# A change to a kernel

A Trainium2 kernel in raw Bass. Each change is traced through the code before it is run; then its result is given, and at the end why.

## The inputs

From the reference program:

~~~python
D_MODEL = 1024
BATCH = 1
SEQ = 256
DEPTH = 2
GRID_W = 64
CTX_LEN = 256
EPS = 1e-6
ROPE_BASE = 10000.0
QBLK = 128
HEAD_DIM = 64
SWA_HEADS = 4
SWA_KV_HEADS = 2
WINDOW = 128
DIFF_HEADS = 4
DIFF_QK_DIM = 32
DIFF_V_DIM = 64
MLA_HEADS = 4
MLA_Q_RANK = 192
MLA_KV_RANK = 128
MLA_NOPE = 64
MLA_ROPE = 32
MLA_V = 64
GDN_HEADS = 4
GDN_DK = 64
GDN_DV = 64
GDN_CONV = 5
GDN_CHUNK = 64
GDN_QKV = 2 * GDN_HEADS * GDN_DK + GDN_HEADS * GDN_DV
N_EXPERTS = 64
N_GROUPS = 8
TOPK_GROUPS = 4
TOP_K = 6
EXPERT_FF = 256
SHARED_FF = 256
ROUTED_SCALE = 2.5
MOE_BLOCK = 128
IN_SPLITS = (
    SWA_HEADS * HEAD_DIM,
    SWA_KV_HEADS * HEAD_DIM,
    SWA_KV_HEADS * HEAD_DIM,
    DIFF_HEADS * 2 * DIFF_QK_DIM,
    DIFF_HEADS * 2 * DIFF_QK_DIM,
    DIFF_HEADS * DIFF_V_DIM,
    MLA_Q_RANK,
    MLA_KV_RANK,
    MLA_ROPE,
    GDN_QKV,
    GDN_HEADS * GDN_DV,
    GDN_HEADS,
    GDN_HEADS,
    GDN_HEADS,
    GDN_HEADS,
)
IN_WIDTH = sum(IN_SPLITS)
~~~

The reference program's inputs, by name, type and shape:

~~~text
x: float32 [1, 256, 1024]
c: float32 [1, 1024]
ctx: float32 [1, 256, 1024]
c_ctx: float32 [1024]
w_ada: float32 [2, 1024, 6144]
b_ada: float32 [2, 6144]
norm1_g: float32 [2, 1024]
norm2_g: float32 [2, 1024]
w_in: float32 [2, 1024, 2672]
w_out: float32 [2, 1024, 1024]
swa_sinks: float32 [2, 4]
diff_lq1: float32 [2, 32]
diff_lk1: float32 [2, 32]
diff_lq2: float32 [2, 32]
diff_lk2: float32 [2, 32]
diff_norm_g: float32 [2, 64]
mla_q_norm_g: float32 [2, 192]
mla_kv_norm_g: float32 [2, 128]
mla_w_uq: float32 [2, 192, 384]
mla_w_ukv: float32 [2, 128, 512]
gdn_conv_w: float32 [2, 5, 768]
gdn_a_log_f: float32 [2, 4]
gdn_a_log_b: float32 [2, 4]
gdn_dt_bias_f: float32 [2, 4]
gdn_dt_bias_b: float32 [2, 4]
gdn_norm_g: float32 [2, 64]
moe_w_router: float32 [2, 1024, 64]
moe_bias: float32 [2, 64]
moe_w_gate: float32 [2, 64, 1024, 256]
moe_w_up: float32 [2, 64, 1024, 256]
moe_w_down: float32 [2, 64, 256, 1024]
shared_w_gate: float32 [2, 1024, 256]
shared_w_up: float32 [2, 1024, 256]
shared_w_down: float32 [2, 256, 1024]
final_norm_g: float32 [1024]
~~~

## The kernel

This version passes the check below. Parts that the changes do not touch are left out, as marked.

~~~python
from contextlib import ExitStack
import math
import numpy as np
import concourse.bass as bass
from concourse import mybir
from concourse.alu_op_type import AluOpType as ALU
ACT = mybir.ActivationFunctionType
AX = mybir.AxisListType
F32 = mybir.dt.float32
I32 = mybir.dt.int32
P = 128
D, KD = 1024, 1024 // P
SEQ = 256
T, NT, NLAT = 512, 4, 2
# ... lines 15 to 41 left out
    assert [count[k] for k in 'WPL'] == [FULL[1], MIDDLE // 2, LIGHT // 4]
# ... lines 43 to 126 left out
class Steps:
# ... lines 128 to 137 left out
    def done(self, engine, step, layer, *at, by=1):
        name = self.name(engine, step, layer)
        self.count[name] = self.count.get(name, 0) + by
        key = (engine, step, layer, *at)
        assert key not in self.seen, key
        self.seen[key] = self.count[name]
        return self.sem(name), by
    def after(self, engine, step, layer, *at):
        name = self.name(engine, step, layer)
        value = self.known[(engine, step, layer, *at)] if self.known else 1
        return self.sem(name), value
LATE = [(0, j, h) for j in range(3, 8) for h in range(2)] + [(1, j, h) for j in range(8) for h in range(2)]
# ... lines 150 to 165 left out
def build(nc, io, out, known):
    with ExitStack() as ctx:
        st = Steps(nc, ctx, known)
        done, after = st.done, st.after
# ... lines 170 to 179 left out
        h_t = sb('h_t', KD * T)
# ... lines 181 to 189 left out
        ARENA = 21296
        arena = sb('arena', ARENA)
        bank = [ctx.enter_context(nc.psum_tensor(f'bank{b}', [P, 512], F32)) for b in range(8)]
        def C(name):
            return cst[:, CO[name][0]:CO[name][1]]
        def area(at, *dims, parts=P, dt=None):
            n = int(np.prod(dims))
            assert at + n <= ARENA, (at, n)
            v = arena[0:parts, at:at + n]
            if dt is not None:
                v = v.bitcast(dt)
            if len(dims) == 2:
                v = v.rearrange("p (a b) -> p a b", b=dims[1])
            if len(dims) == 3:
                v = v.rearrange("p (a b c) -> p a b c", b=dims[1], c=dims[2])
            return v, at + n
        ident, ones = C('ident'), C('ones')
# ... lines 207 to 214 left out
        DZ, at = area(0, NT, 272)
        GP, at_gdn = area(at, 6, 520)
        x_rows, _ = area(at_gdn, NT, D)
        AV, at = area(at_gdn, NT, 128)
        BV, at = area(at, NT, 256)
# ... lines 220 to 229 left out
        QAT, at = area(at_qa, 2, T)
        KAT, at = area(at, T)
        RW, _ = area(at + T, 2, 768)
        DQT, at = area(at, 2, T)
# ... lines 234 to 236 left out
        DKT, at = area(at, 2, T)
        CV, _ = area(at, 6, T)
        PX = [PX3[:, q] for q in range(3)] + [area(at + 512, 512)[0]] + [ring[:, 2 * SLOT + 2048 + 512 * q:2 * SLOT + 2560 + 512 * q] for q in range(4)]
        CQT, at = area(at, 2, T, parts=96)
        CKT, at = area(at, T)
        KV, at = area(at, NT, 512)
        at_kf = at
        KF, at = area(at_kf, NT * 4, 96)
# ... lines 245 to 250 left out
        SM, at = area(at, 512)
        NEGM, at = area(at, NT, 16)
        SUMS, at = area(at, NT, 16)
        RINV, at = area(at, NT, 16)
        ESINK, at = area(at, NT, 4)
        SST, at = area(at, NT, 4)
        GT, _ = area(NT * 272, NT, 768)
        at = at_gdn + 6 * T
        GQ, at = area(at, NT, 512, parts=64)
        GK, at = area(at, NT, 512, parts=64)
        at_w = at + 8 * NT * 8
        GA, at = area(ARENA - 256, NT, 8)
        GG, at = area(at, NT, 8)
        GB, at = area(at, NT, 8)
        GC, at = area(at, NT, 8)
        GN, at = area(at, NT, 8)
        GW, _ = area(at, NT * 8)
        GD, at = area(at, NT, 8)
        EG, at = area(at, NT, 8)
        EKD, at = area(at, NT, 8)
# ... lines 271 to 285 left out
        WK, at = area(0, NT, 6)
        WS, at = area(at, NT)
        VT, at = (arena[0:NE, at:at + T], at + T)
        LST, at = (arena[0:NE, at:at + T], at + T)
        LEFT, at = area(at, 1)
        COLS = NE * (T // CAP + 1)
        KEYS, at = area(at, NE, parts=NE)
        PERM, at = area(at, NE, parts=NE)
        RANKC, at = area(at, 8, parts=NE)
        MASK, at = area(at, NT, NE)
        EID, at = area(at, NE, parts=1, dt=I32)
        TOKF = arena[:, at + 160:at + 160 + N_SETS + 2 * NE]
        CODI, at = (arena[:, at:at + COLS].bitcast(I32), at + COLS)
        TOKI, at = (arena[:, at:at + COLS].bitcast(I32), at + COLS)
        cix, at = (arena[:, at:at + 3].bitcast(I32), at + 3)
        tix, at = (arena[:, at:at + 3].bitcast(I32), at + 3)
        at_sh = at
        HR, _ = area(at_sh, NT, D)
        xg, at = area(at, 3, D)
        SH1, _ = area(at + 2 * T, 2, T)
        SH2, _ = area(at + 4 * T, 2, T)
        xgT, at = area(at, 2, D)
        sg, at = area(at, 2, FF)
        hh, at = area(at, 2, FF)
        hhT, at = area(at, 2, FF)
        extra_at, fifth_at = ARENA - SLOT, ARENA - 2 * SLOT
        assert at <= fifth_at, (at, fifth_at)
        rstd2_s, at = area(fifth_at, T)
        rstd2_t, at = area(at, T)
        LG, at = area(at, NT, 64)
        CH, at = area(at, NT, 64)
        TOP8, at = area(at, NT * 8, 8)
        GSC, at = area(at, NT, 8)
        GT8, at = area(at, NT, 8)
        GIX, at = area(at, NT, 8, dt=I32)
        GIF, at = area(at, NT, 8)
        GMK, at = area(at, NT, 8)
        OHG, at = area(at, NT * 4, 8)
        E8, at = area(at, NT, 8)
        EIX, at = area(at, NT, 8, dt=I32)
        EIF, at = area(at, NT, 8)
        OH, at = area(at, NT * 6, 64)
        OH2, at = area(at, NT * 6, 64)
        VC, at = area(at, NT, 64)
        SCORES, at = area(at, T)
        SHIFT, at = area(at, 2)
        assert at <= extra_at, (at, extra_at)
        NSQ = arena[:, ARENA - KD * T:ARENA].rearrange("p (c t) -> p c t", t=T)
        SQ = arena[:, ARENA - 4 * D:ARENA].rearrange("p (i n) -> p i n", n=D)
# ... lines 335 to 341 stand in the diff
        TOK_MORE = bc[0][:, SEQ:SEQ + 1]
# ... lines 343 to 349 stand in the diff
            return ring[:, q * SLOT:(q + 1) * SLOT]
        def chunk(l, kind, j=0):
            return slot(SLOT_OF[l, kind, j])
# ... lines 353 to 365 left out
        def expert_views(v):
            gu = v[:, 0:2 * KD * FF].rearrange("p (g k n) -> p g k n", g=2, n=FF)
            return gu, v[:, 2 * KD * FF:].rearrange("p (c n) -> p c n", n=D)
# ... lines 369 to 375 left out
        def latent(l):
            return l == DEPTH - 1
        def tiles(l):
            return NLAT if latent(l) else NT
# ... lines 380 to 388 left out
        def keys_alone(l, i):
            return latent(l) and i >= NLAT
# ... lines 391 to 437 left out
        def _(sp):
            def load_chunk(l, kind, j):
                before = BEFORE[l, kind, j]
                if kind == 'router':
                    sp.wait_ge(*after('DVE', 'gdn.end', l))
                elif before:
                    sp.wait_ge(*freed(*before))
                elif l > 0 and (kind, j) != ('in', 3):
                    sp.wait_ge(*after('PE', 'comb.turn', l - 1, SLOT_OF[l, kind, j] + 1))
                elif l > 0:
                    sp.wait_ge(*after('DMA', f'comb{NT - 1}.rows', 0, l - 1))
                    sp.wait_ge(m_sem(l - 1, 'down_done'), len(moe_units(l - 1)))
                v, s = chunk(l, kind, j), st.sem(f'slot{SLOT_OF[l, kind, j]}_loaded')
                def put(dst, src):
                    sp.dma_start(dst, src).then_inc(s, 16)
# ... lines 453 to 486 left out
            def load_expert(l, e, n, gu_sem, dn_sem):
# ... lines 488 to 490 left out
                sp.dma_start(gu[:, 0], w[0].rearrange("(p k) n -> p k n", k=KD)).then_inc(gu_sem, 16)
                sp.dma_start(gu[:, 1], w[1].rearrange("(p k) n -> p k n", k=KD)).then_inc(gu_sem, 16)
                sp.dma_start(dn, w[2].rearrange("(p k) n -> p k n", k=2)).then_inc(dn_sem, 16)
            def load_unit(l, u):
# ... lines 495 to 497 left out
                for m, r in enumerate(unit):
# ... lines 499 to 501 left out
                    else:
                        e = sp.value_load(EID[0:1, r:r + 1], min_val=0, max_val=NE - 1)
                        at_e.append([w[bass.ds(e, 1)].rearrange("o a b -> (o a) b") for w in rows])
                    gu, _ = expert_views(expert_slot(l, n))
                    if n >= SLOTS:
                        sp.wait_ge(m_sem(l, 'up_done'), unit_of(l, n - SLOTS) + 1)
                    elif n == 4:
                        sp.wait_ge(*after('DVE', 'rt.wts', l))
                    elif n > 0:
                        sp.wait_ge(*freed(l, *EXPERT_AFTER[n]))
                    else:
                        sp.wait_ge(*after('DVE', 'gdn.end', l))
                    for g in range(2):
                        sp.dma_start(gu[:, g], at_e[m][g].rearrange("(p k) n -> p k n", k=KD)).then_inc(st.sem(f'gu{n % SLOTS}_loaded'), 16)
                for m, r in enumerate(unit):
                    n = n0 + m
                    _, dn = expert_views(expert_slot(l, n))
                    if n >= SLOTS:
                        sp.wait_ge(m_sem(l, 'down_done'), downs(l, unit_of(l, n - SLOTS) + 1))
                    sp.dma_start(dn, at_e[m][2].rearrange("(p k) n -> p k n", k=2)).then_inc(st.sem(f'dn{n % SLOTS}_loaded'), 16)
            def load_modulation():
                for k in range(len(LATE) - 4, len(LATE)):
                    sp.wait_ge(*after('DMA', f'comb{k % 4}.modulation', 0, k))
                for lw in range(DEPTH):
                    n = 48 - MOD_FROM[lw]
                    src = mod_rows[P * lw:P * lw + P].rearrange("(s r) (m n) -> r m s n", r=32, n=P)
                    for g in range(2):
                        sp.dma_start(MODR[lw][g * n:g * n + n], src[g, MOD_FROM[lw]:48]).then_inc(*done('DMA', 'x.modulation', 0, lw, g, by=16))
            sp.dma_start(cst[:], io['cst'][:, 0:NC]).then_inc(*done('DMA', 'cst.all', 0, by=16))
            for s, name in enumerate(('x', 'ctx')):
                sp.dma_start(x_rows[:, 2 * s:2 * s + 2, :], io[name][0].rearrange("(i p) n -> p i n", p=P)
                             ).then_inc(*done('DMA', 'x.rows', 0, s, by=16))
            load_rows(sp, 0)
            for j in range(3):
                load_chunk(0, 'ada', j)
            for l in range(DEPTH):
                if l > 0:
                    sp.wait_ge(*after('DMA', f'comb{NT - 1}.rows', 0, l - 1))
                    sp.dma_start(TOKENS, io['cst'][:, NC:NC + SEQ]).then_inc(*done('DMA', 'cst.tokens', 0, by=16))
                for lw, kind, j, _ in ring_chunks()[l][3 if l == 0 else 0:]:
                    if (lw, kind) == (0, 'router'):
# ... lines 543 to 549 stand in the diff
                    load_chunk(lw, kind, j)
                sp.wait_ge(*after('DVE', 'rt.ids', l))
                for u in range(len(moe_units(l))):
                    load_unit(l, u)
                n_units, rounds = len(moe_units(l)), len(more_starts(l))
                sp.wait_ge(*after('DVE', 'rt.flag', l))
                with sp.If(sp.value_load(flags[0:1, l:l + 1], min_val=0, max_val=NE * CODES) > 0):
                    with sp.Fori(0, NE) as e:
                        sp.wait_ge(m_sem(l, 'down_done'), downs(l, rounds) * e + downs(l, n_units))
                        load_expert(l, e, 0, m_sem(l, 'more_loaded'), m_sem(l, 'more_loaded'))
                    sp.wait_ge(m_sem(l, 'down_done'), downs(l, NE * rounds + n_units))
        SCAN = {
            'rb': [('Pool', 'scan.cum')], 'kk': [], 'qk': [],
# ... lines 563 to 568 left out
            'm': [('DVE', 'scan.z3'), ('Pool', 'scan.n')], 'mt': [('DVE', 'scan.z3')],
            'x0': [('Pool', 'scan.rk')],
# ... lines 571 to 573 left out
            'qgt': [('Pool', 'scan.qg')],
            'ws0': [('ACT', 'scan.wt')], 'sn0': [('DVE', 'scan.v0'), ('Pool', 'scan.kdec')],
# ... lines 576 to 583 left out
        def skip_scan(l, s, d, name):
            unread = scan_tile(s, d) >= tiles(l)
# ... lines 586 to 687 left out
        def _(pe):
            def mm(o, a, b, first=True, last=True):
                return pe.matmul(o, a, b, start=first, stop=last)
            def tr(o, a):
                return pe.transpose(o, a, ident[0:a.shape[0], 0:a.shape[0]])
            def wait(*step):
                pe.wait_ge(*after(*step))
            def stay_busy(b, n):
                for _ in range(n):
                    mm(bank[b][:], ident, cst[:, 0:512])
            def squares_sum(l, norm, n, sq):
                for c in range(KD):
                    wait('ACT', norm + '.sq', l, c)
                    last = mm(bank[6][:, 0:n], ones, sq[:, c, 0:n], c == 0, c == KD - 1)
                last.then_inc(*done('PE', norm + '.sum', l))
# ... lines 703 to 710 left out
            def turn_modulation(j):
# ... lines 712 to 715 left out
                last.then_inc(*done('PE', 'mod.turn', 0, j))
            def modulate_half(k):
                lw, j, h = LATE[k]
                pe.wait_ge(*loaded(lw, 'half', 2 * j + h))
                if k >= 1:
                    wait('ACT', 'mod.rows', *LATE[k - 1])
                w = kview(chunk(lw, 'half', 2 * j + h), 384)
                for q in range(KD):
# ... lines 724 to 729 stand in the diff
                for strip in range(4):
                    last = mm(o[:, MOD_COLS[lw]:MOD_COLS[lw] + n], MODR[lw][:, strip, :], ident[0:n, 0:n], strip == 0, strip == 3)
                last.then_inc(*done('PE', 'mod.late', lw))
# ... lines 733 to 742 left out
            for l in range(DEPTH):
                n_tok = P * tiles(l)
# ... lines 745 to 748 left out
                if l == 0:
                    for j in range(3):
# ... lines 751 to 753 left out
                        if j == 1:
                            squares_sum(0, 'norm1', T, hT)
# ... lines 756 to 762 stand in the diff
                        wait('ACT', 'conv.silu', l, 3 if half == 0 else 5)
                    else:
# ... lines 765 to 768 left out
                for u in range(UNITS):
                    if u >= 4:
                        wait(evac_engine(u), 'proj.out', l, u - 4)
                    if u < 6:
                        if u == 0:
# ... lines 774 to 782 stand in the diff
                        pi, i = divmod(u - 6, NT)
                        j, a, _, _ = PIECES[pi]
                        if i == 0:
# ... lines 786 to 796 left out
                for k, (src, _, r, _) in enumerate(TR):
                    if k == 0:
                        wait('DVE', 'rope.a.sum', l)
# ... lines 800 to 803 left out
                    if k == 3:
                        wait('DVE', 'rope.b.sum', l)
# ... lines 806 to 809 left out
                    if k == 7:
                        stay_busy(3, 4 if l == 0 else 6)
# ... lines 812 to 835 left out
                for k, (src, _, r, _) in enumerate(TM):
                    if k == 0:
                        wait('ACT', 'up.out', l, 0)
                        stay_busy(6, 2)
                        wait('DVE', 'rope.q.sum', l)
                        wait('ACT', 'up.out', l, 2)
                        wait('DVE', 'up.out', l, 3)
                    if k == 4:
                        wait('Pool', 'kf.rope', l)
# ... lines 845 to 883 left out
                wait('DVE', 'att.y', l, tiles(l) - 1, 1)
# ... lines 885 to 892 left out
                wait('Pool', 'kf.norm', l)
# ... lines 894 to 996 left out
                last.then_inc(*done('PE', 'rt.logits', l, tiles(l) - 1))
# ... lines 998 to 1147 left out
                def start_sum():
                    for i in range(NLAT):
                        for half in range(2):
                            wait('ACT', 'xg.stream', l, i, half)
# ... lines 1152 to 1221 left out
                with pe.If(pe.value_load(flags[0:1, l:l + 1], min_val=0, max_val=NE * CODES) > 0):
                    pe.wait_ge(m_sem(l, 'more_dropped'), (n_tok - CAP) // 8 + latent(l))
                    if latent(l):
                        pe.wait_ge(m_sem(l, 'yy_dve'), 2 * n_units)
                    for k, q in enumerate(starts):
                        last = tr(bank[3 if latent(l) else 6][:, NE * k:NE * k + NE], LST[:, q:q + CAP])
                    last.then_inc(m_sem(l, 'more_turned'), 1)
                    with pe.Fori(0, NE) as e:
                        for k in range(more):
# ... lines 1231 to 1233 left out
                            if latent(l):
# ... lines 1235 to 1252 left out
                            else:
# ... lines 1254 to 1258 left out
                                    last = mm(bank[2][:].rearrange("p (g n) -> p g n", g=2), xgT[:, 0, P * c:P * c + P], gu[:, :, c, :],
                                              c == 0, c == KD - 1)
# ... lines 1261 to 1271 stand in the diff
                    stay_busy(0, 20)
                    wait('Pool', 'xg.diag', l)
                    for i in range(tiles(l)):
                        wait('DVE', 'comb.sum', l, i, 3)
                        if i >= 2:
                            wait('DVE', 'comb.x', l, i - 2, KD - 1)
                        for c in range(KD):
                            o, d = bank[comb_bank(i, c)][:, P * (c % 4):P * (c % 4) + P], slice(P * c, P * c + P)
                            mm(o, YC[:, i % 2, d], ident, True, False)
# ... lines 1281 to 1291 stand in the diff
                dve.wait_ge(*after(*step))
            def copy_out(k, dst, src, factor=1.0):
                if factor == 1.0:
                    return dve.tensor_copy(dst, src)
                return dve.tensor_scalar(dst, src, factor, None, ALU.mult)
            def tt(o, a, b, op=ALU.mult):
                return dve.tensor_tensor(o, a, b, op)
            def stt(o, a, s, b, op0=ALU.mult, op1=ALU.mult):
                return dve.scalar_tensor_tensor(out=o, in0=a, scalar=s, in1=b, op0=op0, op1=op1)
            def bcast(v, *shape):
                return v.unsqueeze(len(v.shape)).broadcast_to(tuple(shape))
            def rope(l, name, v, heads, dim, cos, sin, a, b):
                half = dim // 2
                shape = (P, 2, heads, dim)
                c = cos.rearrange("p (i n) -> p i n", n=dim).unsqueeze(2).broadcast_to(shape)
                s = sin.rearrange("p (i n) -> p i n", n=dim).unsqueeze(2).broadcast_to(shape)
# ... lines 1308 to 1313 left out
                tt(v, a, b, ALU.add).then_inc(*done('DVE', name + '.sum', l))
            def inverse_root(l, norm, n):
                wait('ACT', norm + '.root', l)
                dve.reciprocal(v_rt[:, 0:n], v_rs[:, 0:n]).then_inc(*done('DVE', norm + '.rstd', l))
                wait('DVE', norm + '.rstd', l)
            def add_bias(lw, part, m0, m1):
                md = mod_views(lw)[0]
                if part == 0:
                    src = bank[7][:, 2 * m0:2 * m1].rearrange("p (m g) -> p m g", g=2)
                else:
                    wait('PE', 'mod.late', DEPTH - 1)
                    src = bank[scan_bank(0, 3, 1, 'sn0')][:, MOD_COLS[lw]:MOD_COLS[lw] + 2 * (m1 - m0)].rearrange("p (g m) -> p m g", g=2)
                tt(md[:, m0:m1], src, bcast(cols[lw][:, m0:m1], P, m1 - m0, 2), ALU.add).then_inc(*done('DVE', 'mod.bias', lw, part))
                wait('DVE', 'mod.bias', lw, part)
            def gain(lw, n):
                md, am = mod_views(lw)
                stt(am[:, n], md[:, 8 + 24 * n:16 + 24 * n], 1.0, bcast(cols[lw][:, 48 + 8 * n:56 + 8 * n], P, KD, 2), ALU.add, ALU.mult
                    ).then_inc(*done('DVE', 'mod.gain', lw, n))
            wait('PE', 'start.cols', 0)
            dve.tensor_copy(cols[0][:], bank[0][:, 0:118]).then_inc(*done('DVE', 'start.cols', 0, 0))
            for c in range(1, KD, 2):
                wait('PE', 'start.x', 0, c)
                dve.tensor_copy(xT[:, c], bank[(c + 1) % 8][:]).then_inc(*done('DVE', 'start.x', 0, c))
            for l in range(DEPTH):
                n_tok = P * tiles(l)
                streams = range(2) if not latent(l) else range(1)
# ... lines 1340 to 1342 left out
                if l == 0:
                    for j in range(3):
                        wait('PE', 'mod.chunk', 0, j)
                        if j >= 2:
                            wait('PE', 'mod.turn', 0, j - 2)
# ... lines 1348 to 1351 left out
                if l == 0:
                    inverse_root(l, 'norm1', T)
                if l == 0:
                    wait('PE', 'mod.turn', 0, 2)
# ... lines 1356 to 1358 left out
                def scaled(lw, c, g):
                    q = slice(SEQ * g, SEQ * g + SEQ)
                    stt(hT[:, c, q], xT[:, c, q], mod_views(lw)[1][:, 0, c, g:g + 1], rstd_t[:, q]).then_inc(*done('DVE', 'norm1.scale', lw, c, g))
                def scaled_half(lw, g):
                    q = slice(SEQ * g, SEQ * g + SEQ)
                    wait('ACT', 'norm1.root', lw, g)
                    dve.reciprocal(rstd_t[:, q], rstd_s[:, q]).then_inc(*done('DVE', 'norm1.rstd', lw, g))
                    wait('DVE', 'norm1.rstd', lw, g)
                    for c in range(KD):
                        scaled(lw, c, g)
                if l == 0:
                    for c in range(KD):
                        for g in range(2):
# ... lines 1372 to 1378 stand in the diff
                    src = GP[:, c].rearrange("p (g n) -> p g n", g=2)[:, :, tap:tap + 256]
                    dst = CV[:, c].rearrange("p (g n) -> p g n", g=2)
                    wgt = cols[l][:, 88 + 6 * tap + c:89 + 6 * tap + c]
# ... lines 1382 to 1388 left out
                for u in range(1, UNITS, 2):
# ... lines 1390 to 1408 left out
                    if u == 17:
                        wait('ACT', 'proj.out', l, 14)
                        wait('DVE', 'proj.out', l, 15)
                        wait('DVE', 'rope.a.sum', l)
# ... lines 1413 to 1417 left out
                        dve.tensor_copy(GT[:, n // 2, 512:768], bank[7][:, 0:256]).then_inc(*done('DVE', 'gt.out', l, n))
                wait('ACT', 'lat.root', l)
                dve.reciprocal(SST[:, :, 2:4], SST[:, :, 2:4]).then_inc(*done('DVE', 'lat.rstd', l))
                wait('DVE', 'rope.b.sum', l)
# ... lines 1422 to 1446 left out
                for k in range(1, len(TM), 2):
                    _, dst, r, f = TM[k]
                    wait('PE', 'tm.unit', l, k)
                    if k == 1:
                        wait('Pool', 'kf.rope', l)
# ... lines 1452 to 1456 left out
                dve.tensor_reduce(lamt[:, 0:2], b[:, 516:580].rearrange("p (a n) -> p a n", n=32), AX.X, ALU.add
                                  ).then_inc(*done('DVE', 'lam.sum', l))
# ... lines 1459 to 1470 left out
                            dve.tensor_reduce(NEGM[:, i, m:m + 1], src, AX.X, ALU.max, negate=True).then_inc(*done('DVE', 'att.max', l, u))
# ... lines 1472 to 1479 left out
                                dve.tensor_reduce(RINV[:, i, m:m + 1], src, AX.X, ALU.max).then_inc(*done('DVE', 'att.rowmax', l, u))
# ... lines 1481 to 1489 left out
                            dve.tensor_copy(PXT[:, t % 4, 0:n], bank[4 + t % 2][:, 0:n]).then_inc(*done('DVE', 'att.pt', l, t))
# ... lines 1491 to 1504 left out
                        tt(GA, ga, per_tile(b[:, 652:660]), ALU.add).then_inc(*done('DVE', 'gate.a', l))
                        wait('DVE', 'gate.a', l)
                        dve.tensor_scalar(GN, GA, -1.0, None, ALU.mult).then_inc(*done('DVE', 'gate.n', l))
# ... lines 1508 to 1511 left out
                        dve.tensor_scalar(GB, GB, 1.0, None, ALU.add).then_inc(*done('DVE', 'gate.b1', l))
# ... lines 1513 to 1518 left out
                        stt(GG, GA, -1.0, per_tile(NEXP)).then_inc(*done('DVE', 'gate.g', l))
                        wait('DVE', 'gate.beta', l)
                        dve.tensor_scalar(GN, GB, -1.0, None, ALU.mult).then_inc(*done('DVE', 'gate.nb', l))
                        wait('ACT', 'lam.exp', l)
                        stt(lamt[:, 4:5], lamt[:, 3:4], -lam_init, lamt[:, 2:3], ALU.add, ALU.subtract).then_inc(*done('DVE', 'lam.neg', l))
                        dve.tensor_scalar(b[:, 320:384], b[:, 320:384], 1.0 - lam_init, None, ALU.mult).then_inc(*done('DVE', 'lam.gain', l))
# ... lines 1525 to 1527 left out
                        dve.tensor_reduce(GW[:, a], QSQ[:, a, :], AX.X, ALU.add).then_inc(*done('DVE', 'qk.ss', l, step - 8))
# ... lines 1529 to 1533 left out
                        dve.tensor_scalar(gw3[:, :, 0:4], gw3[:, :, 0:4], 64 ** -0.5, None, ALU.mult).then_inc(*done('DVE', 'qk.qscale', l))
# ... lines 1535 to 1560 left out
                    dve.tensor_reduce(GNS[:, 0:4 * nt], DSQ[:, 0:4 * nt, :], AX.X, ALU.add).then_inc(*done('DVE', 'dif.ss', l))
# ... lines 1562 to 1571 left out
                dve.tensor_copy(GC, bank[0][:, 0:32].rearrange("p (i n) -> p i n", n=8)).then_inc(*done('DVE', 'gc.out', l))
# ... lines 1573 to 1580 left out
                    dve.tensor_copy(GK[:, n // 2, :], bank[turn_bank(n)][0:64, :]).then_inc(*done('DVE', 'gq.out', l, n))
# ... lines 1582 to 1687 left out
                dve.tensor_reduce(GNS[:, 0:4 * nt], GSQ[:, 0:4 * nt, :], AX.X, ALU.add).then_inc(*done('DVE', 'gout.ss', l))
# ... lines 1689 to 1700 left out
                    dve.tensor_copy(YT[:, c, 0:n_tok], bank[c % 4][:, 0:n_tok]).then_inc(*done('DVE', 'yt.out', l, c))
# ... lines 1702 to 1712 left out
                dve.tensor_copy(SHIFT, bank[5][:, 0:2]).then_inc(*done('DVE', 'rt.scaled', l))
# ... lines 1714 to 1751 left out
                dve.tensor_copy(GIF[:, 0:nt], GIX[:, 0:nt]).then_inc(*done('DVE', 'rt.gfloat', l))
# ... lines 1753 to 1958 left out
                def weigh(i):
                    wait('DMA', f'comb{i}.rows', 0, l)
                    wait('ACT', 'rt.first', l, i)
                    for k in range(1, 4):
                        if k > 1:
                            wait('DVE', 'comb.sum', l, i, k - 1)
                        yc = YC[:, i % 2, :]
                        stt(yc, YR[i][:, k, :], WK[:, i, k:k + 1], yc, ALU.mult, ALU.add).then_inc(*done('DVE', 'comb.sum', l, i, k))
                def add_rows(i):
                    wait('PE', 'comb.turn', l, i)
                    q, g = slice(P * i, P * i + P), i // NLAT
                    for c in range(KD):
                        stt(xT[:, c, q], bank[comb_bank(i, c)][:, P * (c % 4):P * (c % 4) + P], md[:, 40 + c, g:g + 1], xT[:, c, q],
                            ALU.mult, ALU.add).then_inc(*done('DVE', 'comb.x', l, i, c))
                if latent(l):
                    for i in range(NLAT):
                        wait('ACT', 'fin.sq', 0, i, HALVES[1])
                        tt(FSS[:, 4 + i:5 + i], FSS[:, 2 * i:2 * i + 1], FSS[:, 2 * i + 1:2 * i + 2], ALU.add).then_inc(*done('DVE', 'fin.ss', 0, i))
                        wait('ACT', 'fin.root', 0, i)
# ... lines 1978 to 1981 left out
                                bank[4 + 2 * i + half][:].rearrange("p (c t) -> p c t", t=SEQ), FRT[:, 2 + i:3 + i],
                                GAIN[:, 2 * half:2 * half + 2]).then_inc(*done('DVE', 'fin.rows', 0, i, half))
                else:
# ... lines 1985 to 1994 stand in the diff
                act.wait_ge(*after(*step))
            def copy_out(dst, src, factor=1.0):
# ... lines 1997 to 1999 left out
            eps, one = C('eps'), C('ones')[:, 0:1]
            def squares(l, norm, n):
                for c in range(KD):
                    func(hT[:, c, 0:n], xT[:, c, 0:n], ACT.Square).then_inc(*done('ACT', norm + '.sq', l, c))
            def root(l, norm, n, dst):
                wait('PE', norm + '.sum', l)
                func(dst[:, 0:n], bank[6][:, 0:n], ACT.Sqrt, bias=eps, scale=1.0 / D).then_inc(*done('ACT', norm + '.root', l))
            def tile_squares(l, i):
                wait('DVE', 'comb.x', l, i, KD - 1)
                func(SQ[:, i, :].rearrange("p (c t) -> p c t", t=P), xT[:, :, P * i:P * i + P], ACT.Square).then_inc(*done('ACT', 'norm1.sq', l + 1, i))
            def half_root(l, g):
                wait('PE', 'norm1.sum', l, 2 * g + 1)
                q = slice(SEQ * g, SEQ * g + SEQ)
                func(rstd_s[:, q], bank[2][:, q], ACT.Sqrt, bias=eps, scale=1.0 / D).then_inc(*done('ACT', 'norm1.root', l, g))
            wait('DVE', 'start.cols', 0, 0)
            wait('Pool', 'start.cond', 0)
# ... lines 2016 to 2019 left out
            for l in range(DEPTH):
                n_tok, nt = P * tiles(l), tiles(l)
                streams = range(2) if not latent(l) else range(1)
                md = mod[l][:].rearrange("p (m g) -> p m g", g=2)
                b = bc[l]
                if l == 0:
                    wait('DVE', 'start.x', 0, 7)
# ... lines 2027 to 2041 stand in the diff
                    if u % 2 == 0:
                        if u >= 6:
                            pi, i = divmod(u - 6, NT)
# ... lines 2045 to 2057 left out
                    if l == 0:
                        wait('PE', 'mod.half', *LATE[u])
                        if u >= 4:
                            wait('DMA', f'comb{u % 4}.modulation', 0, u - 4)
                        copy_out(RWH[:, u % 4, :], bank[4][:, 0:384]).then_inc(*done('ACT', 'mod.rows', *LATE[u]))
                        lw, j, h = LATE[u]
                        wait('ACT', 'mod.rows', *LATE[u])
                        act.dma_start(mod_rows[P * lw:P * lw + P, 768 * j + 384 * h:768 * j + 384 * h + 384], RWH[:, u % 4, :]
                                      ).then_inc(*done('DMA', f'comb{u % 4}.modulation', 0, u, by=16))
# ... lines 2067 to 2072 left out
                for i in range(NT):
                    for q, (a_, n_) in enumerate(((0, 192), (192, 128))):
                        if i or q:
                            wait('ACT', 'lat.sq', l, i if q else i - 1, 1 - q)
                        func(SM[:, 0:n_], CC[:, i, a_:a_ + n_], ACT.Square, accum_out=SST[:, i, q:q + 1]).then_inc(*done('ACT', 'lat.sq', l, i, q))
                wait('ACT', 'lat.sq', l, NT - 1, 1)
                func(SST[:, :, 2], SST[:, :, 0], ACT.Sqrt, bias=eps, scale=1.0 / 192)
                func(SST[:, :, 3], SST[:, :, 1], ACT.Sqrt, bias=eps, scale=1.0 / 128).then_inc(*done('ACT', 'lat.root', l))
                for k in range(0, len(TR), 2):
                    _, dst, r, f = TR[k]
                    wait('PE', 'tr.unit', l, k)
                    if k == 0:
                        wait('DVE', 'rope.k.sum', l)
# ... lines 2086 to 2091 left out
                for k in range(0, len(TM), 2):
                    _, dst, r, f = TM[k]
                    wait('PE', 'tm.unit', l, k)
                    if k == 0:
                        wait('Pool', 'kf.rope', l)
                    copy_out(dst[0:r], bank[(6 + k) % 8][0:r, :], f).then_inc(*done('ACT', 'tm.out', l, k))
                pairs = 8 * nt
                wait('Pool', 'kf.rope', l)
                for step in range(pairs + 2):
# ... lines 2101 to 2121 left out
                    if step == 2:
                        wait('DVE', 'lam.sum', l)
# ... lines 2124 to 2129 left out
                        func(GG, GG, ACT.Ln, bias=one).then_inc(*done('ACT', 'gate.ln', l))
                    if step in (0, 1, 3, 8):
                        n = (0, 1, 3, 8).index(step)
                        wait('DVE', 'gt.out', l, 7)
                        func(QSQ[:, 8 * n:8 * n + 8, :].rearrange("p h n -> p (h n)"), GT[:, n, 0:512], ACT.Square).then_inc(*done('ACT', 'qk.sq', l, n))
                    if step == 10:
                        wait('DVE', 'qk.ss', l, 1)
                        func(GW, GW, ACT.Sqrt, bias=eps).then_inc(*done('ACT', 'qk.root', l))
# ... lines 2138 to 2193 left out
                def shift(c):
# ... lines 2195 to 2198 left out
                    last.then_inc(*done('ACT', 'norm2.bias', l, c))
# ... lines 2200 to 2239 left out
                if latent(l):
                    wait('DVE', 'rt.wts', l)
                    for i in range(NLAT):
                        for half in range(2):
                            wait('PE', 'xg.stream', l, i, half)
                            copy_out(yy[:, i, 512 * half:512 * half + 512], bank[4 + 2 * i + half][:]).then_inc(*done('ACT', 'xg.stream', l, i, half))
                    by_code = wk_rows.rearrange("(i p e) o -> p i (e o)", p=P, e=8)
                    act.dma_start(by_code[:, :, 0:TOPK], WK[:, 0:tiles(l), :]).then_inc(*done('DMA', 'x.weights', 0, 0, by=16))
                    act.dma_start(by_code[:, :, TOPK:8], WK[:, 0:tiles(l), 0:8 - TOPK]).then_inc(*done('DMA', 'x.weights', 0, 1, by=16))
# ... lines 2249 to 2254 left out
                else:
                    wait('DVE', 'mod.bias', 1, 1)
# ... lines 2257 to 2260 left out
                with act.If(act.value_load(flags[0:1, l:l + 1], min_val=0, max_val=NE * CODES) > 0):
                    if latent(l):
# ... lines 2263 to 2274 left out
                def weigh_first(i):
                    wait('DMA', f'comb{i}.rows', 0, l)
                    if i >= 2:
                        wait('PE', 'comb.turn', l, i - 2)
                    copy_out(YC[:, i % 2, :], YR[i][:, 0, :], WK[:, i, 0:1]).then_inc(*done('ACT', 'rt.first', l, i))
                y_k = y_rows.rearrange("(t e) n -> t e n", e=8)
                if latent(l):
                    func(FRT[:, 0:1], eps, ACT.Sqrt).then_inc(*done('ACT', 'fin.table', 0))
                    for i in range(NLAT):
                        for k, half in enumerate(HALVES):
                            act.wait_ge(m_sem(l, 'acc_part'), 2 * i + k + 1)
                            if k:
                                wait('ACT', 'fin.sq', 0, i, HALVES[0])
                            elif i:
                                wait('ACT', 'fin.sq', 0, i - 1, HALVES[1])
                            func(sg.rearrange("p r n -> p (r n)"), bank[4 + 2 * i + half][:], ACT.Square, accum_out=FSS[:, 2 * i + half:2 * i + half + 1]
                                 ).then_inc(*done('ACT', 'fin.sq', 0, i, half))
                        wait('ACT', 'fin.table', 0)
                        wait('DVE', 'fin.ss', 0, i)
                        func(FRT[:, i:i + 1], FSS[:, 4 + i:5 + i], ACT.Sqrt, bias=eps, scale=1.0 / D).then_inc(*done('ACT', 'fin.root', 0, i))
                else:
                    for i in range(nt):
# ... lines 2297 to 2299 left out
                        act.dma_start(YR[i], y_k[P * i:P * i + P, 0:TOPK, :]).then_inc(*done('DMA', f'comb{i}.rows', 0, l, by=16))
                    weigh_first(0)
                    weigh_first(1)
                    weigh_first(2)
# ... lines 2304 to 2312 stand in the diff
                    act.dma_start(out[0, P * i:P * i + P, 512 * half:512 * half + 512], HR[:, i, 512 * half:512 * half + 512]
                                  ).then_inc(*done('DMA', 'result.out', 0, i, half, by=16))
            wait('DMA', 'result.out', 0, NLAT - 1, HALVES[1])
        @block.gpsimd
        def _(pool):
            def wait(*step):
                pool.wait_ge(*after(*step))
            def tt(o, a, b, op=ALU.mult):
                return pool.tensor_tensor(o, a, b, op)
            def load_vectors(l):
# ... lines 2323 to 2331 left out
                assert q == BCW
            pool.memset(cond[:], 0.0).then_inc(*done('Pool', 'start.cond', 0))
            pool.memset(GP, 0.0).then_inc(*done('Pool', 'pad.zero', 0))
            wait('PE', 'proj.unit', 0, 3, 1)
            load_vectors(0)
            for l in range(DEPTH):
                n_tok = P * tiles(l)
                if l > 0:
                    wait('DVE', 'comb.x', l - 1, NT - 1, KD - 1)
                    pool.memset(GP, 0.0).then_inc(*done('Pool', 'pad.zero', l))
                for v in range(4, 8):
                    wait(evac_engine(v), 'up.out', l, v)
                wait('DVE', 'rope.k.sum', l)
                if l == 0:
                    for k in range(len(LATE) - 4, len(LATE)):
                        wait('DMA', f'comb{k % 4}.modulation', 0, k)
                kf = KF.rearrange("p (i h) n -> p i h n", h=4)
                pool.tensor_copy(KF[:, :, 0:64], KV.rearrange("p i (h n) -> p (i h) n", n=128)[:, :, 0:64]).then_inc(*done('Pool', 'kf.own', l))
                pool.tensor_copy(kf[:, :, :, 64:96], CC[:, :, 320:352].unsqueeze(2).broadcast_to((P, NT, 4, 32))
                                 ).then_inc(*done('Pool', 'kf.rope', l))
# ... lines 2352 to 2356 left out
                tt(qk, qk, GW.rearrange("p (i h) -> p i h", h=8).unsqueeze(3).broadcast_to((P, NT, 8, 64))).then_inc(*done('Pool', 'kf.norm', l))
                wait('Pool', 'kf.norm', l)
                wait('DVE', 'gate.nb', l)
                heads = lambda v: v.rearrange("p (h n) -> p h n", h=4)
                for s, name in POOL_SCAN:
                    for d in range(2):
# ... lines 2363 to 2376 left out
                        elif name == 'rv':
                            if s > 0:
                                wait('PE', 'scan.x0', l, s - 1, d)
                            elif d == 0:
                                wait('ACT', 'gc.ekd', l)
                                tt(BEG, GB, EG).then_inc(*done('Pool', 'scan.beg', l))
                            last = tt(r[:, :, 0:64], v, four(GB[:, i, 4 * d:4 * d + 4]))
                        elif name == 'rk':
                            wait('Pool', 'scan.beg', l)
# ... lines 2386 to 2400 left out
                if l > 0:
                    wait('PE', 'out.unit', l, KD - 1)
                    pool.memset(xg[:, 2], 0.0).then_inc(*done('Pool', 'xg.zero', l))
                wait('DVE', 'norm2.rstd', l)
                wait('PE', 'rt.products', l)
                for c in range(KD):
                    if SCALED_BY[c] == 'Pool':
                        tt(hT[:, c, 0:n_tok], hT[:, c, 0:n_tok], rstd2_t[:, 0:n_tok]).then_inc(*done('Pool', 'norm2.scale', l, c))
# ... lines 2409 to 2411 left out
                last.then_inc(*done('Pool', 'xg.wprod', l))
                wait('DMA', 'h2row0.out', l, tiles(l) - 2)
                wait('DMA', 'h2row1.out', l, tiles(l) - 1)
                if l > 0:
                    wait('Pool', 'xg.zero', l)
# ... lines 2417 to 2437 left out
                def gather_rows(u):
                    q = unit_column(l, u)
                    pool.indirect_dma_start(xg[:, u % RING, :], None, h2_rows, bass.IndirectOffsetOnAxis(ap=TOKI[:, q:q + 1], axis=0),
# ... lines 2441 to 2445 left out
                def gather_set(n):
                    q = SETS[n][0]
                    pool.indirect_dma_start(xg[:, n % RING, :], None, h2_rows, bass.IndirectOffsetOnAxis(ap=TOKI[:, q:q + 1], axis=0),
# ... lines 2449 to 2454 left out
                if latent(l):
                    for n in range(RING):
                        gather_set(n)
                    pool.memset(WSL, 0.0).then_inc(*done('Pool', 'xg.weights', l))
                    wait('DMA', 'x.weights', 0, 1)
                    wait('Pool', 'xg.weights', l)
# ... lines 2461 to 2471 left out
                else:
                    for u in range(RING):
                        gather_rows(u)
                    for u in range(n_units):
# ... lines 2476 to 2479 left out
                            gather_rows(u + RING)
                        pool.wait_ge(m_sem(l, 'yy_dve'), u + 1)
                        pool.wait_ge(m_sem(l, 'yy_act'), u + 1)
# ... lines 2483 to 2491 stand in the diff
                    pool.wait_ge(m_sem(l, 'more_codes'), 2 + latent(l))
                    with pool.Fori(0, NE * more) as q:
                        if latent(l):
# ... lines 2495 to 2500 left out
                            pool.indirect_dma_start(WSL[:, N_SETS:N_SETS + 1], None, wk_rows, bass.IndirectOffsetOnAxis(ap=cix[:, 0:1], axis=0),
                                                    bounds_check=last_weight, oob_is_err=False).then_inc(m_sem(l, 'w_loaded0'), 16)
# ... lines 2503 to 2508 stand in the diff
         'gdn_a_log_f', 'gdn_a_log_b', 'gdn_dt_bias_f', 'gdn_dt_bias_b', 'gdn_norm_g', 'moe_w_router', 'moe_bias', 'moe_w_gate',
         'moe_w_up', 'moe_w_down', 'shared_w_gate', 'shared_w_up', 'shared_w_down', 'final_norm_g')
def program(nc, arrays, known):
    io = {n: nc.dram_tensor('in_' + n, a.shape, F32, kind="ExternalInput").ap() for n, a in arrays.items()}
    out = nc.dram_tensor('out_0', (1, SEQ, D), F32, kind="ExternalOutput").ap()
# ... lines 2514 to 2524 left out
~~~

## The check

Each version is built for the chip and then run in the instruction-level simulator with its race detector on. The run must end, and the outputs must be finite and agree with the reference within bounds. A version can fail by a data race, a semaphore race, a deadlock, NaN or inf, wrong values, a read of memory that it has not written, or a refusal by the build. The simulator fills memory that was never written with NaN and refuses most reads of bytes that still belong to an earlier tile.

## Change 1, to the kernel above

~~~diff
--- before.py
+++ after.py
@@ -335,7 +335,8 @@
         yy = h_t[:, 0:3 * D].rearrange("p (a b) -> p a b", b=D)
         rows_at, at = area(at_sh, 12, D)
         YR = [rows_at[:, 0:TOPK], rows_at[:, TOPK:2 * TOPK]] + [ring[:, q * SLOT:(q + 1) * SLOT].rearrange("p (k n) -> p k n", n=D) for q in (1, 2)]
-        YC = h_t[:, 0:2 * D].rearrange("p (a n) -> p a n", n=D)
+        YC, at = area(at, 2, D)
+        assert at <= ARENA - 4 * D, (at, ARENA - 4 * D)
         SEL = h_t[:, 3 * D:3 * D + 2 * SEQ].rearrange("p (q t) -> p q t", t=SEQ)
         WSL = h_t[:, 3 * D + 2 * SEQ:3 * D + 2 * SEQ + N_SETS + 1]
         TOKENS = bc[0][:, 0:SEQ]
@@ -343,7 +344,7 @@
         GATE = xT[:, 0:4, SEQ:T]
         GAIN = xT[:, 4:8, SEQ:T]
         FSS, FRT = GNS[:, 0:8], GNS[:, 8:12]
-        DG = h_t[:, 3 * D:4 * D].rearrange("p (i k t) -> p i k t", k=2, t=P)
+        DG = SQ[:, NT - 1].rearrange("p (i k t) -> p i k t", k=2, t=P)
         def slot(q):
             if q >= 4:
                 return ring[:, 2 * SLOT + (q - 4) * SLOT // 2:2 * SLOT + (q - 3) * SLOT // 2]
@@ -543,7 +544,7 @@
                         load_modulation()
                     if (lw, kind, j) == (1, 'out', 0):
                         sp.wait_ge(*after('DMA', 'x.gate', 0))
-                        sp.wait_ge(*after('ACT', 'norm1.bias', 1, KD - 1))
+                        sp.wait_ge(*after('ACT', 'norm1.bias', 1, KD - 1, 1))
                         for n, (dst, src) in enumerate(((GATE, gate_row[0]), (GAIN, io['final_norm_g']))):
                             sp.dma_start(dst, src.partition_broadcast(P).rearrange("p (c t) -> p c t", t=SEQ)
                                          ).then_inc(*done('DMA', 'cst.final', 0, n, by=16))
@@ -724,6 +725,11 @@
                     rows4 = slice(32 * (q % 4), 32 * (q % 4) + 32)
                     last = mm(bank[4][rows4, 0:384], SC[:, q, :], w[:, q, :], q < 4, q >= 4)
                 last.then_inc(*done('PE', 'mod.half', lw, j, h))
+            def tile_squares_sum(lw, i):
+                wait('ACT', 'norm1.sq', lw, i)
+                for c in range(KD):
+                    last = mm(bank[2][:, P * i:P * i + P], ones, SQ[:, i, P * c:P * c + P], c == 0, c == KD - 1)
+                last.then_inc(*done('PE', 'norm1.sum', lw, i))
             def turn_late(lw):
                 wait('DMA', 'x.modulation', 0, DEPTH - 1, 1)
                 n, o = 2 * (48 - MOD_FROM[lw]), bank[scan_bank(0, 3, 1, 'sn0')]
@@ -756,7 +762,8 @@
                         if j >= 1:
                             turn_modulation(j - 1)
                     turn_modulation(2)
-                stay_busy(5 if l == 0 else 0, 3 if l == 0 else 4)
+                if l == 0:
+                    stay_busy(5, 3)
                 def turn_gdn(n):
                     i, half = divmod(n, 2)
                     if i == 0:
@@ -774,9 +781,12 @@
                             pe.wait_ge(*loaded(l, 'in', 3))
                             w = kview(chunk(l, 'in', 3), 768)
                         n = scan_tokens(l, u)
+                        if l > 0 and u == 1:
+                            tile_squares_sum(l, NT - 1)
+                            wait('DVE', 'comb.x', l - 1, NT - 1, KD - 1)
                         for k in range(KD):
-                            if u == 0:
-                                wait('ACT', 'norm1.bias', l, k)
+                            if u == 0 or l > 0 and u == 2:
+                                wait('ACT', 'norm1.bias', l, k, 0 if l > 0 and u == 0 else 1)
                             last = mm(bank[u % 4][:, 0:n], w[:, k, P * u:P * u + P], hT[:, k, 0:n], k == 0, k == KD - 1)
                         last.then_inc(*done('PE', 'proj.dqkv', l, u))
                     else:
@@ -1261,11 +1271,6 @@
                                 last.then_inc(m_sem(l, 'up_done'), 1)
                                 inner_turn(q, 0)
                                 down(q, 0, (0,), 0)
-                def tile_squares_sum(i):
-                    wait('ACT', 'norm1.sq', l + 1, i)
-                    for c in range(KD):
-                        last = mm(bank[2][:, P * i:P * i + P], ones, SQ[:, i, P * c:P * c + P], c == 0, c == KD - 1)
-                    last.then_inc(*done('PE', 'norm1.sum', l + 1, i))
                 if latent(l):
                     accumulate(N_SETS - 1)
                 else:
@@ -1281,11 +1286,10 @@
                             for k in (4, 5):
                                 last = mm(o, YR[i][:, k, d], DG[:, i, k - 4, :], False, k == 5)
                         last.then_inc(*done('PE', 'comb.turn', l, i))
-                        if i >= 2:
-                            tile_squares_sum(i - 2)
-                    for i in range(tiles(l) - 2, tiles(l)):
-                        tile_squares_sum(i)
-                    wait('DVE', 'comb.x', l, tiles(l) - 1, KD - 1)
+                        if i == 2:
+                            tile_squares_sum(l + 1, 0)
+                            tile_squares_sum(l + 1, 1)
+                    tile_squares_sum(l + 1, 2)
         @block.vector
         def _(dve):
             def wait(*step):
@@ -1372,7 +1376,7 @@
                             scaled(0, c, g)
                 else:
                     scaled_half(l, 1)
-                wait('ACT', 'norm1.bias', l, KD - 1)
+                wait('ACT', 'norm1.bias', l, KD - 1, 1)
                 wait('Pool', 'pad.zero', l)
                 def convolve(n):
                     tap, c = divmod(n, 6)
@@ -1985,10 +1989,10 @@
                     for i in range(nt + 1):
                         if i < nt:
                             weigh(i)
+                        if i == nt:
+                            scaled_half(l + 1, 0)
                         if i >= 1:
                             add_rows(i - 1)
-                    wait('PE', 'comb.turn', l, nt - 1)
-                    scaled_half(l + 1, 0)
         @block.scalar
         def _(act):
             def wait(*step):
@@ -2027,15 +2031,16 @@
                     wait('ACT', 'start.x', 0, 6)
                     squares(l, 'norm1', T)
                     root(l, 'norm1', T, rstd_s)
-                else:
-                    half_root(l, 1)
                 for n in range(2 * KD):
+                    if l > 0 and n == KD:
+                        tile_squares(l - 1, NT - 1)
+                        half_root(l, 1)
                     c, g = divmod(n, 2) if l == 0 else (n % KD, n // KD)
                     wait('DVE', 'norm1.scale', l, c, g)
                     q = slice(SEQ * g, SEQ * g + SEQ)
                     last = func(hT[:, c, q], hT[:, c, q], ACT.Identity, bias=md[:, c, g:g + 1])
-                    if g == 1:
-                        last.then_inc(*done('ACT', 'norm1.bias', l, c))
+                    if g == 1 or l > 0:
+                        last.then_inc(*done('ACT', 'norm1.bias', l, c, g))
                 wait('Pool', 'pad.zero', l)
                 wait('DVE', 'norm1.scale', l, KD - 1, 1)
                 for u in range(UNITS):
@@ -2304,9 +2309,8 @@
                     tile_squares(l, 0)
                     weigh_first(3)
                     tile_squares(l, 1)
+                    tile_squares(l, 2)
                     half_root(l + 1, 0)
-                    tile_squares(l, 2)
-                    tile_squares(l, 3)
             for i in range(NLAT):
                 for half in HALVES:
                     wait('DVE', 'fin.rows', 0, i, half)
@@ -2483,9 +2487,6 @@
                         if u >= RING:
                             pool.wait_ge(m_sem(l, f'yy_sent{u % RING}'), 16 * (u // RING))
                         scatter_rows(u)
-                    wait('DVE', 'rt.wts', l)
-                    tt(DG[:, 0:tiles(l)], ident.unsqueeze(1).unsqueeze(1).broadcast_to((P, tiles(l), 2, P)),
-                       WK[:, 0:tiles(l), 4:6].unsqueeze(3).broadcast_to((P, tiles(l), 2, P))).then_inc(*done('Pool', 'xg.diag', l))
                 more = len(more_starts(l))
                 wait('DVE', 'rt.flag', l)
                 with pool.If(pool.value_load(flags[0:1, l:l + 1], min_val=0, max_val=NE * CODES) > 0):
@@ -2503,6 +2504,10 @@
                         else:
                             gather(NE + q, 0, n_units + q)
                             scatter(NE + q, n_units + q, 0, 16 * q + 16 * in_slot(l, 0))
+                if not latent(l):
+                    wait('DVE', 'rt.wts', l)
+                    tt(DG[:, 0:tiles(l)], ident.unsqueeze(1).unsqueeze(1).broadcast_to((P, tiles(l), 2, P)),
+                       WK[:, 0:tiles(l), 4:6].unsqueeze(3).broadcast_to((P, tiles(l), 2, P))).then_inc(*done('Pool', 'xg.diag', l))
         return st.seen
 NAMES = ('x', 'c', 'ctx', 'c_ctx', 'w_ada', 'b_ada', 'norm1_g', 'norm2_g', 'w_in', 'w_out', 'swa_sinks', 'diff_lq1', 'diff_lk1',
          'diff_lq2', 'diff_lk2', 'diff_norm_g', 'mla_q_norm_g', 'mla_kv_norm_g', 'mla_w_uq', 'mla_w_ukv', 'gdn_conv_w',
~~~

### Trace

1. Hunks in order.
   - `YC` moves from `h_t[:, 0:2*D]` to the arena after `rows_at`, with a new assert.
   - `DG` moves from `h_t[:, 3*D:4*D]` to `SQ[:, NT - 1]`.
   - SP's wait on `norm1.bias` gains an index.
   - `tile_squares_sum(lw, i)` becomes a PE helper that writes bank 2.
   - `stay_busy(0, 4)` goes from layer 1.
   - PE sums tile 3 at `u == 1` of layer 1; bias waits split by g.
   - The old helper goes. Sums 0 and 1 come after `comb.turn` 2, sum 2 after the loop, and the final `comb.x` wait leaves layer 0.
   - DVE's wait gains an index, and `scaled_half(l + 1, 0)` runs before `add_rows(3)`.
   - ACT does `tile_squares` 3 and `half_root(l, 1)` at `n == KD`; `norm1.bias` now increments for g = 0 as well.
   - ACT's `tile_squares(l, 2)` moves ahead of `half_root(l + 1, 0)`, and tile 3 is dropped there.
   - Pool writes `DG` after its If.

2. Space of `YC`. It ends at `at_sh + 12*1024 + 2*1024 = at_sh + 14336`, and must stay at or below 21296 - 4096 = 17200, so `at_sh` may reach 2864. The parts are WK 24, WS 4, VT 512, LST 512, LEFT 1, KEYS 64, PERM 64, RANKC 8, MASK 256 and EID 64 = 1509. Two COLS and 6 more follow. CAP is not printed. With CAP 128, COLS is 320, `at_sh` is 2155, and YC ends at 16491. With CAP 64, COLS is 576 and YC ends at 17003. Either fits.

3. Who owned the `YC` bytes before? An expert holds 2*8*256 + 2*1024 = 6144 elements, which puts `fifth_at` near 9008 and `extra_at` near 15152. YC (about 14443 to 16491) crosses both slots. Its first write is `weigh_first(0)` behind `wait('DMA', f'comb{i}.rows', 0, l)`. The rows gathered there come from scatters that follow `yy_dve` and `yy_act`, which follow the down matmuls. The exact ACT waits before that load stand in lines 2297 to 2299, left out. `YR[0]` already occupies fifth-slot bytes behind the same load. Reuse of the two YC halves closes on `wait('PE', 'comb.turn', l, i - 2)`.

4. `DG` in SQ tile 3, elements 20272 to 21296, shape 4*2*128 = 1024. Pool waits `yy_dve` and `yy_act` up to `u + 1` for every unit before the new `tt`, so the extra slot's reads are over. Both inputs and the output are SBUF, legal for Pool. PE reads it after `wait('Pool', 'xg.diag', l)`, through tile 3's turn. The overwrite is `tile_squares(l - 1, NT - 1)`, which waits `comb.x` 3, 7, and that follows `comb.turn` 3. No collision there.

5. `hT` is written before tile 3 is added. Could `scaled_half(1, 0)` strike something live? It writes columns 0:256 of every `hT` chunk. YC and DG have left `h_t`; yy was read by scatters finished before the rows load. It reads `xT` columns 0:256, while `add_rows(3)` touches 384:512. The `xT` values of tiles 0 and 1 reach it through `norm1.root`, whose chain passes `norm1.sq` and `comb.x`. The placement of `rstd_t` is in lines left out.

6. Does the reordered layer-0 tail deadlock? DVE: weigh 3, add 2, scaled_half 0, add 3. ACT: squares 1, squares 2 (needs `comb.x` 2), half_root 0 (needs `norm1.sum` 1). PE: turn 2, sums 0 and 1, turn 3 (needs `comb.sum` 3 and `comb.x` 1), sum 2. Each wait is satisfied by earlier work.

7. Layer 1 start. ACT biases g = 0 for c = 0..7. PE unit 0 waits `norm1.bias` with g = 0. At n = 8 ACT squares tile 3 after `comb.x` 3 and waits `norm1.sum` 3. PE gives that at u = 1, whose projection goes to bank 1. At u = 2, bank 2 is written after waiting `norm1.bias` with g = 1, hence after `half_root(1, 1)` read it. Units 0 and 1 may read only tokens 0:256; `scan_tokens` is left out, so that limit is not visible. Unit 0 writes bank 0 perhaps beside `add_rows(3)`; `comb_bank` is not printed, so no finding is taken from it.

8. Index changes: for l = 0 the count still rises only for g = 1, with key `(c, 1)`. The printed SP, DVE and PE waits use matching keys. Sums are recorded 0, 1, 2, 3 for layer 1 in PE order.

9. Bank 2 at the end of layer 0. Is the ACT read ordered against sum 2? ACT now has:
   - `tile_squares(l, 2)`, which increments `norm1.sq` 2;
   - `half_root(l + 1, 0)`, which reads `bank[2][:, 0:256]`.

   PE has, after turn 3, `tile_squares_sum(l + 1, 2)`, whose only wait is `wait('ACT', 'norm1.sq', lw, i)` with i = 2; it writes `bank[2][:, 256:384]`. Meeting `norm1.sq` 2 says the Square finished, and nothing of the following Sqrt. Formerly the Sqrt preceded Square 2 on ACT, so the same wait put the read first.

10. Could another edge close it? Turn 3 waits `comb.sum` 3, 3, which DVE completes before `scaled_half`, and `comb.x` 1, earlier still. `comb.x` 3 would carry the root's completion, because DVE waits `norm1.root` ahead of `add_rows(3)`. The deleted `wait('DVE', 'comb.x', l, tiles(l) - 1, KD - 1)` stood after the sums anyway, and its replacement is at u = 1. ACT's `norm1.root` 0 is waited on by DVE alone. So PE's eight matmuls into bank 2 and ACT's read of bank 2 have no order.

11. Is disjoint-column access harmless? The Trainium skill's PSUM page says that engines on one bank and quadrant at the same time collide even at disjoint columns, with wrong reads, and asks for ordering by bank. Both accesses span all 128 partitions. In time they may miss each other, since turn 3 keeps PE busy while DVE adds tile 2, but that is only likely.

12. Weighing. Space, aliases of YC and DG, and the wait cycle hold on the printed lines. The one printed fault is the unordered pair on bank 2: ACT's `half_root(1, 0)` and PE's sum of tile 2. Values would otherwise be right, so the forecast is that the race detector reports a PSUM bank conflict; the remaining doubt is whether it counts disjoint columns when the timing keeps them apart.

Verdict before the run: it fails with a data race (chance of passing: 30 in 100).

### Result

The version failed with a data race.

~~~text
PsumBankConflict: PSUM bank conflict (core 0): PE WRITE(bank2) and the earlier Activation READ(bank2) both use PSUM bank 2, partitions 0-31, and nothing orders them: the earlier instruction is Activation instruction #611 and engine PE is only synchronized with Activation instructions through #610.
Prior Instruction I-18030 : ACT Activation wait:S[PE_norm1_1]>=2 out=[dt.float32@arena_set+5744:[[21296, 128], [1, 256]]] in=[dt.float32@bank2_set:[[512, 128], [1, 256]], dt.float32@cst_set+2584:[[2653, 128], [1, 1]], 0.0009765625, 0] func=ActivationFunctionType.Sqrt  update:S[ACT_norm1_1]++1
Current Instruction I-8634 :  PE Matmult wait:S[ACT_norm1_1]>=3 out=[dt.float32@bank2_set+256:[[512, 128], [1, 128]]] in=[dt.float32@arena_set+19248:[[21296, 128], [1, 128]], dt.float32@cst_set+128:[[2653, 128], [1, 128]]] start_tensor_calc=True stop_tensor_calc=False tile_size=(128, 128) tile_position=(0, 0) 
~~~

## Trying a fix

Step 9 found this: PE's write is the tile 2 sum at `bank2_set+256`, released by `S[ACT_norm1_1]>=3`; Activation #611 is the unordered Sqrt of `half_root(1, 0)`. PE must wait for `norm1.root` 0; this leaves ACT's new order intact.

~~~diff
--- before.py
+++ after.py
@@ -1290,4 +1290,5 @@
                             tile_squares_sum(l + 1, 0)
                             tile_squares_sum(l + 1, 1)
+                    wait('ACT', 'norm1.root', l + 1, 0)
                     tile_squares_sum(l + 1, 2)
         @block.vector
~~~

The wait puts the Sqrt before PE's next write to bank 2. It closes no cycle: that Sqrt needs only `norm1.sum` 1, issued before turn 3. The tile 3 sum already follows it through `norm1.sq` 3. No space or count changes. What remains is layer 1, which the stop may have hidden: the unprinted `scan_tokens` and `comb_bank` must suit units 0 and 1. Likely they do, so a pass is expected. Chance of passing: 80 in 100.

The patched version passed the check.

The pass confirms that the added wait is enough for this check; the patched version was not run on a chip. It cures the fault and gives up only PE's freedom to sum tile 2 before the Sqrt. Putting the Sqrt back ahead of Square 2 would also mend it, undoing ACT's new order. "needs only `norm1.sum` 1" omits Square 2 ahead on ACT, with its `comb.x` 2; that rests on turn 2, which PE issues before the added wait, so still no cycle closes. The forecast guessed at `scan_tokens` and `comb_bank`.

## Why change 1 failed

The rule comes from the message and the Trainium skill's PSUM page: two engines on one bank and quadrant must be ordered, disjoint columns included. Before the change, the Sqrt stood ahead of `tile_squares(l, 2)` on ACT, so PE's wait for Square 2 also covered the read. By that page an overlap on a chip raises `PSUM_COLLISION` and mostly corrupts the read. Whether the timing overlaps there is not run.

The trace in hindsight. Step 9 decided it, and step 10 shut the alternative edges. Step 3 has one false detail, which does not touch the verdict: `YR[0]` starts at `at_sh` and is 6144 long, so with `at_sh` at most 2864 it ends at or below 9008 and never enters the fifth slot; it is `YR[1]` that lies on those bytes, behind its own row load. The result settles step 12's doubt: the checker does count disjoint columns. Steps 3, 5 and 7 rested partly on left-out lines (the waits before the row load, the placement of `rstd_t`, `comb_bank` and `scan_tokens`). Step 2 assumed values for CAP. The patched version, which differs from the failing one by one added wait, passed with those parts unchanged.

To carry over. When another engine's wait names one instruction, and a read or write that stood ahead of that instruction moves behind it on the same engine, check whether some wait still covers that access. In PSUM, check by bank and quadrant, not by column.
